# A change to a kernel

A Trainium2 kernel in Tile. Each change is traced through the code before it is run; then its result is given, and at the end why.

## The inputs

From the reference program:

~~~python
D_MODEL = 1024
BATCH = 1
SEQ = 2048
DEPTH = 1
DEC_BATCH = 8
DEC_SEQ = 4
PAST_LEN = 16384
PAGE_SIZE = 128
D_MIX = D_MODEL
W_A = D_MIX // 2
W_B = D_MIX - W_A
H_A = 8
HD_A = W_A // H_A
CONV_W = 4
LRU_C = 8.0
S5_GROUP = 16
G_B = W_B // S5_GROUP
N_S5 = 64
D_FF = 4 * D_MODEL
ALPHA = (2.0 * DEPTH) ** 0.25
BETA = (8.0 * DEPTH) ** -0.25
LN_EPS = 1e-5
kernel_name = "hymba_rglru_s5_deepnorm_adaln_step"
~~~

The reference program's inputs, by name, type and shape:

~~~text
x_prompt: float32 [1, 2048, 1024]
x_sample: float32 [8, 4, 1024]
state_conv: float32 [1, 8, 3, 512]
state_rglru_h: float32 [1, 8, 512]
state_s5_re: float32 [1, 8, 32, 64]
state_s5_im: float32 [1, 8, 32, 64]
c_prompt: float32 [1, 1024]
c_sample: float32 [8, 1024]
ada_w: float32 [1, 1024, 6144]
ada_b: float32 [1, 6144]
in_proj: float32 [1, 1024, 1536]
conv_w: float32 [1, 4, 512]
conv_b: float32 [1, 512]
rg_wr: float32 [1, 8, 64, 64]
rg_br: float32 [1, 8, 64]
rg_wi: float32 [1, 8, 64, 64]
rg_bi: float32 [1, 8, 64]
rg_lam: float32 [1, 512]
s5_a_re: float32 [1, 32, 64]
s5_a_im: float32 [1, 32, 64]
s5_log_dt: float32 [1, 32]
s5_b_re: float32 [1, 32, 64, 16]
s5_b_im: float32 [1, 32, 64, 16]
s5_c_re: float32 [1, 32, 16, 64]
s5_c_im: float32 [1, 32, 16, 64]
s5_d: float32 [1, 32, 16]
glu_w: float32 [1, 512, 512]
glu_b: float32 [1, 512]
out_proj: float32 [1, 1024, 1024]
ln1_g: float32 [1, 1024]
ln1_b: float32 [1, 1024]
mlp_w1: float32 [1, 1024, 4096]
mlp_b1: float32 [1, 4096]
mlp_w2: float32 [1, 4096, 1024]
mlp_b2: float32 [1, 1024]
ln2_g: float32 [1, 1024]
ln2_b: float32 [1, 1024]
~~~

## The kernel

This version passes the check below. Parts that the changes do not touch are left out, as marked.

~~~python
import math
from contextlib import ExitStack
import concourse.bass as bass
import concourse.tile as tile
from concourse import mybir
from concourse.masks import make_identity
from concourse._compat import with_exitstack
F32 = mybir.dt.float32
F32R = mybir.dt.float32r
I32 = mybir.dt.int32
AF = mybir.ActivationFunctionType
ALU = mybir.AluOpType
PSUM = bass.MemoryType.PSUM
DRAM = bass.MemoryType.DRAM
P = 128
D = 1024
KD = D // P
TP = 2048
NS, JS = 8, 4
TS = NS * JS
T = TP + TS
FF = 4096
G, NST, KC = 32, 64, 16
L = 8
NCH = TP // L
NC2 = NCH + 2 * NS
ALPHA = 2.0 ** 0.25
EPS = 1e-5
MAGIC = 12582912.0
@with_exitstack
def trunk(ctx: ExitStack, tc: tile.TileContext, *args):
    nc = tc.nc
    a = dict(zip(_INS, args[: len(_INS)]))
    outs = args[len(_INS):]
    (o_yp, o_ys, o_cp, o_hp, o_srp, o_sip, o_cs, o_hs, o_srs, o_sis) = outs
    V, S, Q, PE, SP = nc.vector, nc.scalar, nc.gpsimd, nc.tensor, nc.sync
    def tt(eng, out, in0, in1, op):
        return eng.tensor_tensor(out=out, in0=in0, in1=in1, op=op)
    def mul(eng, out, x, y):
        return tt(eng, out, x, y, ALU.mult)
    def add(eng, out, x, y):
        return tt(eng, out, x, y, ALU.add)
    def sub(eng, out, x, y):
        return tt(eng, out, x, y, ALU.subtract)
    def ts(eng, out, in0, s1, s2=None, op0=ALU.mult, op1=ALU.add):
        if s2 is None:
            eng.tensor_scalar(out, in0, s1, None, op0)
        else:
            eng.tensor_scalar(out, in0, s1, s2, op0, op1)
    def stt(out, in0, s, in1, op0=ALU.mult, op1=ALU.add):
        return V.scalar_tensor_tensor(out, in0, s, in1, op0, op1)
    def act(out, in_, f, **kw):
        return S.activation(out, in_, f, **kw).ins
    def f32(ap):
        return ap.bitcast(F32)
    def after_all(firsts, thens):
        for x in thens:
            for y in firsts:
                tc.add_manual_dep(x, y.name, mybir.DependencyInfo(mybir.DependencyClass.NoSync,
                                                                  mybir.DependencyReason.DATA), reason="table order")
    def split(hi, lo, src, eng):
        act(hi, src, AF.Copy)
        return sub(eng, lo, src, f32(hi))
    cst = ctx.enter_context(tc.tile_pool(name="cst", bufs=1))
    dr = ctx.enter_context(tc.tile_pool(name="dr", bufs=1, space=DRAM))
    def ctile(shape, nm, dt=F32):
        return cst.tile(shape, dt, tag=nm, name=nm)
    def dtile(shape, nm):
        return dr.tile(shape, F32, tag=nm, name=nm)
    Hd = dtile([KD, P, T], "Hd")
    Ud = dtile([4, L, P, NC2], "Ud")
    Yd = dtile([4, L, P, NC2], "Yd")
    Gd = dtile([4, P, T], "Gd")
    Xd = dtile([4, P, T], "Xd")
    Nd = dtile([KD, P, T], "Nd")
    Od = {g: dtile([4, 4, P, 704], f"Od{g}") for g in (1, 2)}
    Cd = dtile([2, 2, KD, P, 348], "Cd")
    BCd = dtile([4, P, 2, 8, P], "BCd")
    Td = dtile([240, 512], "Td")
    ident = ctile([P, P], "ident")
    make_identity(nc, ident)
    rowsA = [("ada_b", 48)]
    rowsB = [("mlp_b1", 32), ("conv_w", 16), ("conv_b", 4), ("rg_br", 4), ("rg_bi", 4), ("rg_lam", 4), ("glu_b", 4),
             ("mlp_b2", 8), ("ln1_g", 8), ("ln1_b", 8)]
    vec = {}
    mods = ctile([P, 48, 9], "mods")
    sc1p = ctile([P, KD, 9], "sc1p")
    cT = ctile([P, KD, 32], "cT")
    V.memset(cT, 0.0)
    sel = ctile([P, 2, 9], "sel")
    for n in range(2):
        add(V, sel[:, n, :], ident[:, 64 * n:64 * n + 9], ident[:, 64 * n + 32:64 * n + 41])
    ada_w = a["ada_w"][0]
    SH1, SC1, G1, SH2, SC2, G2 = [mods[:, 8 * i:8 * i + 8, :] for i in range(6)]
    xp = a["x_prompt"][0]
    xs = a["x_sample"].rearrange("s j d -> (s j) d")
    inw = a["in_proj"][0]
    xst = {}
    def rpool(name, bufs=1):
        return tc.tile_pool(name=name, bufs=bufs, side="right", reuse_waits="tile")
    def lpool(name, bufs=1):
        return tc.tile_pool(name=name, bufs=bufs, reuse_waits="tile")
    def bank(name, bufs=1):
        return tc.tile_pool(name=name, bufs=bufs, space=PSUM, reuse_waits="tile")
    psum = ctx.enter_context(bank("ps"))
    def ptile(shape, tag, nm):
        return psum.tile(shape, F32, tag=tag, name=nm, bufs=2)
    rp = ctx.enter_context(lpool("rp"))
    def raw_tile(nm):
        return rp.tile([P, D], F32, tag="raw", name=nm, bufs=3)
    stage = [raw_tile]
    last_pair = [None]
    wpa = ctx.enter_context(lpool("wpa"))
    wpb_cm = lpool("wpb")
    wpb = wpb_cm.__enter__()
    def wslot(nm, which, pool, bufs=5):
        return pool.tile([P, D], F32R, tag="w" + which, name=which + nm, bufs=bufs)
    def wpair(nm, src, eng, pool, view=None, scale=None, after_ins=None, hi_on_v=False):
        raw = stage[0]("r" + nm)
        with tc.issue_after(after_ins) if after_ins is not None else ExitStack():
            last_pair[0] = SP.dma_start(raw if view is None else view(raw), src).ins
        wh, wl = wslot(nm, "h", pool), wslot(nm, "l", pool)
        if scale is None:
            if hi_on_v:
                V.tensor_copy(wh, raw)
                sub(eng, wl, raw, f32(wh))
            else:
                split(wh, wl, raw, eng)
        else:
            ts(V, wh, raw, scale)
            stt(wl, raw, scale, f32(wh), ALU.mult, ALU.subtract)
        return wh, wl
    def by_k(t):
        return t.rearrange("p (k c) -> p k c", k=KD)
    def ada_load(sec, k, t):
        last_pair[0] = SP.dma_start(t, ada_w[k * P:(k + 1) * P, sec * D:(sec + 1) * D]).ins
        return t
    def ada_mm(pa, k, ws):
        for e, w in enumerate(ws):
            for n in range(2):
                q = 64 * n + 32 * e
                PE.matmul(pa[q:q + 32, :], cT[:, k + e, :], w[:, n * 512:n * 512 + 512], start=(k == 0),
                          stop=(k == KD - 2), tile_position=(0, q))
    def ada_fin(pa, sec):
        sb = raw_tile(f"adasb{sec}")[:, 0:512]
        V.tensor_copy(sb, pa)
        pm = ptile([P, 4, 2, 9], "C", f"pm{sec}")
        for k in range(4):
            PE.matmul(pm[:, k, :], sb[:, k * P:k * P + P], sel, start=True, stop=True)
        add(V, mods[:, sec * 8:sec * 8 + 8, :].rearrange("p (n k) s -> p k n s", n=2), pm,
            vec["ada_b"][:, sec * 8:sec * 8 + 8].rearrange("p (n k) -> p k n", n=2).unsqueeze(3).to_broadcast([P, 4, 2, 9]))
    def load_w(m, eng, pool, after_ins=None):
        wh, wl = wpair(f"win{m}", inw[:, m * P:m * P + P].rearrange("(k p) c -> p k c", p=P), eng, pool, by_k,
                       after_ins=after_ins)
        return by_k(wh), by_k(wl)
    RAW_GATE = (6, 7)
    GLU_BANKS, OUT_BANKS = "AB", "DB"
    def small(nm, n=4):
        return ctile([P, n], nm)
# ... lines 160 to 166 left out
    def rg_consts():
        z = small("z")
        ez = small("ez")
        s0 = small("s0")
        s1 = small("s1")
        lam = vec["rg_lam"]
        ts(V, z, lam, -1.0, None, ALU.mult)
# ... lines 174 to 177 left out
        mul(V, s0, s0, ez)
        mul(V, s1, s0, s0)
        acc = small("spacc")
        ts(V, acc, s1, 2.0 / 19.0, 2.0 / 17.0)
        for d in (15, 13, 11, 9, 7, 5, 3, 1):
            mul(V, acc, acc, s1)
            ts(V, acc, acc, 2.0 / d, None, ALU.add)
        mul(V, acc, acc, s0)
# ... lines 186 to 189 left out
    def rg_tile(rg, nm, tag, dt=F32, bufs=1, w=288):
        return rg.tile([P, 4, w], dt, tag=tag, name=nm, bufs=bufs)
    def rg_weights(rg):
        wgh = rg.tile([P, 2, 4, P], F32R, tag="wgh", name="wgh")
        wgl = rg.tile([P, 2, 4, P], F32R, tag="wgl", name="wgl")
        wgr = rg.tile([P, 2, 4, P], F32, tag="xc", name="wgr", bufs=2)
        Q.memset(wgr, 0.0)
        for g, key in enumerate(("rg_wr", "rg_wi")):
# ... lines 198 to 201 left out
        sct = rg.tile([24, 512], F32, tag="rr", name="sct")
        SP.dma_start(sct, a["state_conv"][0].rearrange("s w f -> (s w) f"))
        sht = rg.tile([8, 512], F32, tag="gi", name="sht")
# ... lines 205 to 209 left out
        xas = rg.tile([P, 4, NS, 7], F32, tag="xas", name="xas")
        V.tensor_copy(xas[:, :, :, 0:3], pst[:, :, 0:24].rearrange("p f (s w) -> p f s w", w=3))
        h0s = rg.tile([P, 4, NS], F32, tag="h0s", name="h0s")
        V.tensor_copy(h0s, pst[:, :, 24:32])
        rgs.update(wgh=wgh, wgl=wgl, xas=xas, h0s=h0s, h=None)
    def rg_conv(rg, pi):
        last = pi == 7
# ... lines 217 to 243 left out
    def rg_gates(rg, pi):
# ... lines 245 to 259 left out
        if pi:
            after_all(rgs[pi - 1]["root"], sig)
        b.update(rr=rr, gi=gi, th=th, sig=sig)
    def rg_scan(rg, pi):
        b = rgs[pi]
# ... lines 265 to 280 left out
        if last:
            a0 = rr[:, :, npr:n].rearrange("p f (s j) -> p f s j", j=JS)[:, :, :, 0]
            b0 = gi[:, :, npr:n].rearrange("p f (s j) -> p f s j", j=JS)[:, :, :, 0]
            t8 = rg.tile([P, 4, NS], F32, tag="t8", name="t8")
# ... lines 285 to 290 left out
        hp = rg.tile([P, 4], F32, tag="hp", name=f"hp{pi}", bufs=2)
# ... lines 292 to 298 left out
        yh = pool.tile([P, 4, 288], F32R, tag="yah", name=f"yah{pi}")
        yl = pool.tile([P, 4, 288], F32R, tag="yal", name=f"yal{pi}")
        split(yh[:, :, :n], yl[:, :, :n], gt[:, :, :n], Q)
        b["ya"] = (yh, yl)
    with lpool("ab") as ab:
        def halves(nm):
            return [(ab.tile([P, 4, 288], F32R, tag="hh", name=f"{nm}h{q}", bufs=4),
                     ab.tile([P, 4, 288], F32R, tag="hl", name=f"{nm}l{q}", bufs=4)) for q in range(2)]
        def proj(w, hs, nt, nm):
            wh, wl = w
            acc = ptile([P, 288], "A", nm)
            for k in range(KD):
                hh, hl = hs[k // 4]
                kk = k % 4
                PE.matmul(acc[:, :nt], wh[:, k, :], hh[:, kk, :nt], start=(k == 0), stop=False)
                PE.matmul(acc[:, :nt], wh[:, k, :], hl[:, kk, :nt], start=False, stop=False)
                PE.matmul(acc[:, :nt], wl[:, k, :], hh[:, kk, :nt], start=False, stop=(k == KD - 1))
            return acc
        def piece(hb):
            return hb * 256, 256 + (TS if hb == 7 else 0)
        u_out = {}
        WX = V, Q, Q, Q
        XB, WB = 4, 4
        def load_x(hb):
            xst[hb] = []
            for i in range(2):
                x = f32(wslot(f"x{hb}_{i}", "lh"[i], wpb))
                with tc.issue_after(u_out[hb - XB] if hb > 4 else last_pair[0]):
                    last_pair[0] = SP.dma_start(x, xp[hb * 256 + i * P:hb * 256 + i * P + P, :]).ins
                xst[hb].append(x)
        def make_h(hb):
            t0, nt = piece(hb)
            hfs = [ab.tile([P, 4, 288], F32, tag="hf", name=f"hf{hb}_{q}", bufs=2) for q in range(2)]
# ... lines 332 to 375 left out
        BARE = 2
        free = iter(["hh", "hl"] * 4)
        def early_tile(nm):
            return ab.tile([P, 4, 288], F32, tag=next(free), name=nm, bufs=4).rearrange("p f t -> p (f t)")[:, 0:D]
# ... lines 380 to 390 left out
        for nm, rows in (("A", rowsA), ("B", rowsB)):
            n = sum(r for _, r in rows)
            rt = ab.tile([P, 4, 288], F32, tag="hf", name="rt" + nm, bufs=2)[:, 0, 0:P]
# ... lines 394 to 399 left out
        def ada_early(sec, tile_):
            pa = ptile([P, 512], "D", f"pa{sec}")
            for k in range(0, KD, 2):
                ada_mm(pa, k, [ada_load(sec, k + e, tile_(f"ada{sec}_{k + e}")) for e in range(2)])
                for _ in range(2):
                    if vjobs:
                        S.dma_start(*vjobs.pop(0))
            return pa
        def vec_fin(nm):
            rt, rows, n = vec.pop(nm)
            ps = ptile([P, P], "C", "vps" + nm)
            PE.transpose(ps[:, :n], rt[:n, :], ident[:n, :n])
            vt = ctile([P, n], "vec" + nm)
            V.tensor_copy(vt, ps[:, :n])
            o = 0
            for key, r in rows:
                vec[key] = vt[:, o:o + r]
                o += r
# ... lines 418 to 435 left out
        def put_u(hb, m, xb, shift=None):
            ncc = 32 + (16 if hb == 7 else 0)
            if shift is not None:
                ts(V, xb[:, :, 0:32], xb[:, :, 0:32], shift, None, ALU.add)
            u_out[hb] = SP.dma_start(Ud[m, :, :, hb * 32:hb * 32 + ncc].rearrange("j p c -> p j c"), xb[:, :, :ncc]).ins
        for hb in range(8):
# ... lines 442 to 449 left out
            for m in range(4):
# ... lines 451 to 456 left out
                else:
                    xb = ab.tile([P, L, 48], F32, tag="stg", name=f"xb{hb}_{m}", bufs=4)
# ... lines 459 to 463 left out
                if hb >= BARE:
                    put_u(hb, m, xb)
            if not hb:
                ada_fin(pa0, 0)
                rg_consts()
        pair, s5_fin = s5r
        def load_h(hb):
            t0, nt = piece(hb)
            hs = halves(f"b{hb}")
            for q in range(2):
                hh, hl = hs[q]
                hf = ab.tile([P, 4, 288], F32, tag="hf", name=f"hg{hb}_{q}", bufs=2)
# ... lines 476 to 491 left out
        RG_AT = 5
        PAIR_U = [2.0 * i for i in range(16)] + [99]
        for hb in range(8):
# ... lines 495 to 503 left out
                gate_ps[0] = lambda nm: ptile([P, 512], "B", nm)
# ... lines 505 to 511 left out
            for m in range(8):
# ... lines 513 to 517 left out
                st = ab.tile([P, 384], F32, tag="stg", name=f"st{hb}_{m}", bufs=4)
# ... lines 519 to 525 left out
                        pa = ptile([P, 512], "D", f"pa{sec}")
# ... lines 527 to 532 left out
    AG = ctile([P, KD], "AG")
    AB = ctile([P, KD, 9], "AB")
# ... lines 535 to 545 left out
    def rstd_of(pool, mv, nm, np_):
        r = pool.tile([P, 1], F32, tag="rstd", name=nm, bufs=2)[:np_]
        v = pool.tile([P, 1], F32, tag="rvar", name=nm + "v", bufs=2)[:np_]
        t = pool.tile([P, 1], F32, tag="rtmp", name=nm + "t", bufs=2)[:np_]
        ts(V, v, mv[:, 1:2], EPS, None, ALU.add)
        V.tensor_scalar(t.bitcast(I32), v.bitcast(I32), 1, None, ALU.arith_shift_right)
        V.tensor_scalar(r.bitcast(I32), t.bitcast(I32), -1.0, 1597463007.0, ALU.mult, ALU.add)
        ts(V, v, v, -0.5, None, ALU.mult)
        for _ in range(3):
            stt(t, r, v, r, ALU.mult, ALU.mult)
            stt(r, t, 1.5, r, ALU.add, ALU.mult)
        return r
    HW = 348
    p5 = []
    last_w = [None]
    groups = [(0, 696, 348), (696, 692, 346), (1388, 660, 346)]
    NCK = FF // P // 2
    h2 = {}
    def h2_tile(pool, nm, gidx, n):
        h2[nm] = [pool.tile([P, 4, n * HW], F32R, tag=f"h2{nm}{x}", name=f"h2{nm}{x}{gidx}") for x in "hl"]
    def affine(x, ks, gidx, on_v=False):
# ... lines 567 to 578 left out
    def sums(ra, rb, w):
        a1, a2, b1, b2 = ra[..., :w], ra[..., w:], rb[..., :w], rb[..., w:]
        sub(V, a1, a2, a1)
        sub(V, a2, b2, a2)
        sub(V, b2, b2, a1)
        sub(V, b1, b1, b2)
    def h2_put(nm, kk, o, x, eng):
        n = x.shape[-1]
        ks = kk if isinstance(kk, int) else slice(*kk)
        split(h2[nm][0][:, ks, o:o + n], h2[nm][1][:, ks, o:o + n], x, eng)
    def first_rows(kk, hs, tile_):
        g0, npr, w = groups[0]
        rr = []
        for h in hs:
            r = tile_(f"nf{kk}_{h}_{len(hs)}")[:, :2 * w]
            last_w[0] = SP.dma_start(r, Nd[4 * h + kk, :, g0:g0 + 2 * w]).ins
            affine(r.unsqueeze(1), (4 * h + kk,), 0, len(hs) == 1)
            rr.append(r)
        return rr
    def first_h(tile_):
        w = groups[0][2]
        for nm, n in (("b1", 1), ("t13", 2), ("t42", 2)):
            h2_tile(p5r, nm, 0, n)
        for kk in range(4):
            ra, rb = first_rows(kk, (0, 1), tile_)
            h2_put("b1", kk, 0, ra[:, :w], Q)
            sums(ra, rb, w)
            h2_put("t13", kk, 0, ra, Q)
            h2_put("t42", kk, 0, rb, V)
    def first_b2(tile_):
        h2_tile(p5[0], "b2", 0, 2)
        for kk in range(4):
            rb, = first_rows(kk, (1,), tile_)
            h2_put("b2", kk, 0, rb, V if kk % 2 else Q)
    def stage_h(gidx, kk, tile_):
        g0, npr, w = groups[gidx]
        n = 2 * w
        rr = []
        for h in range(2):
            r = tile_(f"nh{gidx}_{kk}_{h}")[:, :n]
            with tc.issue_after(last_w[0]):
                SP.dma_start(r, Nd[4 * h + kk, :, g0:g0 + n])
            affine(r.unsqueeze(1), (4 * h + kk,), gidx)
            rr.append(r)
        Bd = Od[gidx]
        SP.dma_start(Bd[0, kk, :, :w], rr[0][:, :w])
        SP.dma_start(Bd[1, kk, :, :n], rr[1])
        sums(rr[0], rr[1], w)
        SP.dma_start(Bd[2, kk, :, :n], rr[0])
        SP.dma_start(Bd[3, kk, :, :n], rr[1])
    def conv_h(gidx, tile_):
        w = groups[gidx][2]
        for i, nm in enumerate(("b1", "b2", "t13", "t42")):
            h2_tile(p5[0] if nm == "b2" else p5r, nm, gidx, 2 if i else 1)
        e = 0
        for nm, i, o in (("b1", 0, 0), ("b2", 1, 0), ("b2", 1, w), ("t42", 3, 0), ("t13", 2, 0), ("t42", 3, w),
                         ("t13", 2, w)):
            for kk in (0, 2):
                x = tile_(f"h{nm}{gidx}_{o}_{kk}")[:, :2 * w].rearrange("p (k t) -> p k t", k=2)
                with tc.issue_after(last_w[0]):
                    SP.dma_start(x, Od[gidx][i, kk:kk + 2, :, o:o + w].rearrange("k p t -> p k t"))
                h2_put(nm, (kk, kk + 2), o, x, CE[gidx - 1][e])
            e += 1
            yield
    CE = (Q, V, Q, Q, Q, V, V), (Q, V, Q, Q, Q, V, V)
    w1, w2 = a["mlp_w1"][0], a["mlp_w2"][0]
    turn4 = {"s": 0, "r": 0}
    SLOTS, RAWS = ["hhhhhs"], ["ltltltltl"]
    def quad(kind, nm):
        pat = (SLOTS if kind == "s" else RAWS)[0]
        x = pat[turn4[kind] % len(pat)]
        turn4[kind] += 1
        t = p5[0].tile([P, D], F32R, tag="slot" + x, name=nm, bufs=1 if x == "s" else 4) if x in "st" else wslot(nm, x, wpa)
        return t if kind == "s" else f32(t)
    def w_load(t, src):
        with ExitStack() as es:
            if last_w[0] is not None:
                es.enter_context(tc.issue_after(last_w[0]))
            last_w[0] = SP.dma_start(t, src).ins
    def operand(nm, v):
        t = quad("s", nm)
        hi, lo = (t[:, 512 * i:512 * i + 512].rearrange("p (a b) -> p a b", a=v.shape[1]) for i in range(2))
        split(hi, lo, v, Q)
        return hi, lo
    def order_of(gidx, c):
        if c:
            return "a11", "a12", "s2", "s1", "s3", "s4", "a22"
        return ("a11", "a12", "s4", "s2", "s1", "s3", "a22") if gidx else ("a11", "s2", "s1", "s3", "a22", "a12", "s4")
    def weights(gidx, c):
        nm = f"{gidx}_{c}"
        r = []
        for h in range(2):
            t = stage[0](f"rw1{h}_{nm}").rearrange("p (k c) -> p k c", k=4)
            w_load(t, w1[512 * h:512 * h + 512, c * 256:c * 256 + 256].rearrange("(k p) c -> p k c", p=P))
            r.append(t)
        a11, a21 = r[0][:, :, 0:P], r[0][:, :, P:2 * P]
        a12, a22 = r[1][:, :, 0:P], r[1][:, :, P:2 * P]
        at = {"a11": a11, "a12": a12, "a22": a22, "s1": a21, "s2": a11, "s3": a21, "s4": a12}
        ops, led = {}, False
        for key in order_of(gidx, c):
            if key[0] == "s" and not led:
                led = True
                add(V, a21, a21, a22)
                sub(V, a11, a21, a11)
            if key == "s3":
                sub(V, a21, a22, a11)
            elif key == "s4":
                sub(V, a12, a12, a11)
            ops[key] = operand(f"w1{key}_{nm}", at[key])
        return ops
    def weights2(gidx, c):
        r = []
        for f in range(2):
            t = stage[0](f"rw2{f}_{gidx}_{c}")
            w_load(t, w2[(2 * c + f) * P:(2 * c + f) * P + P, :])
            r.append(t)
        return [[operand(f"w2{f}{s_}_{gidx}_{c}", r[f][:, 512 * s_:512 * s_ + 512].unsqueeze(1)) for f in range(2)]
                for s_ in range(2)]
    p4_cm = lpool("p4")
    p4 = p4_cm.__enter__()
    turns = {}
    def rot(tags, nm):
        turns[tags] = turns.get(tags, -1) + 1
        return ptile([P, 512], tags[turns[tags] % len(tags)], nm)
    gate_ps[0] = lambda nm: rot(GLU_BANKS, nm)
    ya_pool[0] = p4
    rg_scan(rg, 1)
    def glu_in(pi):
        last = pi == 7
        npr = 256
        n = npr + (TS if last else 0)
        c0, ncp = pi * 32, 32
        ncc = ncp + (16 if last else 0)
        if pi:
            gy = p4.tile([P, 4, 288], F32, tag="gy", name=f"gy{pi}")
        else:
            gy = raw_tile("gy0").rearrange("p (f t) -> p f t", f=4)
        for f in range(4):
            SP.dma_start(gy[:, f, :npr].rearrange("p (i c) -> p i c", i=L),
                         Yd[f, :, :, c0:c0 + ncp].rearrange("i p c -> p i c"))
        if last:
            Q.tensor_copy(gy[:, :, npr:n], ysm)
        if pi:
            gyh = p4.tile([P, 4, 288], F32R, tag="gyh", name=f"gyh{pi}")
            gyl = p4.tile([P, 4, 288], F32R, tag="gyl", name=f"gyl{pi}")
        else:
            gyh, gyl = (wslot("gy0", x, wpb).rearrange("p (f t) -> p f t", f=4) for x in "hl")
        split(gyh[:, :, :n], gyl[:, :, :n], gy[:, :, :n], Q)
        return gy, gyh, gyl
    gy0 = glu_in(0)
    gw = []
    for k in range(2):
        wh, wl = wpair(f"glu{k}", a["glu_w"][0][2 * k * P:2 * k * P + 2 * P, :].rearrange("(k p) c -> p k c", p=P), V, wpa,
                       lambda t: t.rearrange("p (k c) -> p k c", k=2))
        gw.append((wh.rearrange("p (k c) -> p k c", k=2), wl.rearrange("p (k c) -> p k c", k=2)))
    hgb = p4.tile([P, 4], F32, tag="hgb", name="hgb")
    ts(V, hgb, vec["glu_b"], 0.5, None, ALU.mult)
    wo = []
    for k in range(KD):
        wo.append(wpair(f"wo{k}", a["out_proj"][0][k * P:k * P + P, :], V if k < 4 else Q, wpa if k < 3 else wpb,
                        scale=0.5 if k >= 4 else None, hi_on_v=k < 4))
    def g1_rows(dst, col, np_):
        g1x = raw_tile(f"g1x{np_}").rearrange("p (k t) -> p k t", k=KD)
        if col == 0:
            V.tensor_copy(g1x, G1[:, :, 0:1].to_broadcast([P, KD, P]))
        else:
            for k in range(KD):
                V.tensor_copy(g1x[:, k, :TS].rearrange("p (s j) -> p s j", j=JS),
                              G1[:, k, 1:9].unsqueeze(2).to_broadcast([P, NS, JS]))
        for half in range(2):
            pr = ptile([P, 4, P], "C", f"g1p{np_}_{half}")[:np_]
            for q in range(4):
                PE.transpose(pr[:, q, :], g1x[:, half * 4 + q, :np_], ident)
            act(dst[:np_, half * 512:half * 512 + 512], pr.rearrange("p q t -> p (q t)"), AF.Copy)
    ys = raw_tile("ysmp")[:, :512].rearrange("p (f i h s) -> p f i h s", f=4, i=L, h=2)
    ysm = p4.tile([P, 4, TS], F32, tag="ysm", name="ysm")
# ... lines 755 to 758 left out
    def glu_block(pi):
# ... lines 760 to 763 left out
        yh = p4.tile([P, 4, 288], F32R, tag="ybh", name=f"ybh{pi}", bufs=2)
        yl = p4.tile([P, 4, 288], F32R, tag="ybl", name=f"ybl{pi}", bufs=2)
# ... lines 766 to 791 left out
    def out_block(pi, ya, yb):
        t0 = pi * 256
        tiles = ([(256, TS, True)] if pi == 7 else []) + [(0, P, False), (P, P, False)]
        for ti, (o, w, smp) in enumerate(tiles):
# ... lines 796 to 798 left out
            if smp:
# ... lines 800 to 808 left out
                os_ = p4.tile([P, D], F32, tag="res", name="os")
            for half in range(2):
# ... lines 811 to 826 left out
                stt(xt[:w, hs], xt[:w, hs], ALPHA, ac[:w, :])
            work = lambda *x, at=(pi, ti, xt, w, smp, t0 + o): norm(*at, *x)
            if pi == 7 and ti in DEFER:
                deferred.append(work)
            else:
                work(p4)
    DEFER = (1, 2)
    deferred = []
    def norm(pi, ti, xt, w, smp, t, pool):
        st = pool.tile([P, 2, 6], F32, tag="st5", name=f"st_{pi}_{ti}", bufs=2)
        mv = pool.tile([P, 2], F32, tag="mv5", name=f"mv_{pi}_{ti}", bufs=2)
# ... lines 838 to 846 left out
        else:
            nT = pool.tile([P, D], F32, tag="res", name=f"nT{pi}_{ti}").rearrange("p (k t) -> p k t", k=KD)
# ... lines 849 to 855 left out
    def state_out():
        for nm, src, n in (("h", hout, 36), ("c", cout, 108)):
            pst = ptile([P, P], "C", "pst" + nm)[:n]
            PE.transpose(pst, src.rearrange("p f i -> p (f i)"), ident)
            ho = p4.tile([P, P], F32, tag="o" + nm, name="o" + nm)[:n]
# ... lines 861 to 871 left out
    g1r = p4.tile([P, D], F32, tag="g1r", name="g1r")
    g1_rows(g1r, 0, P)
    rg_conv(rg, 2)
    for pi in range(8):
# ... lines 876 to 879 left out
        if pi == 7:
# ... lines 881 to 883 left out
            def spare(tags, bufs, n):
                it = iter(tags * 3)
                return lambda nm: p4.tile([P, n], F32, tag=next(it), name=nm, bufs=bufs)
            stage[0] = spare(("ybh", "ybl"), 2, D)
            SLOTS[0] = "hl"
            wts = weights(0, 0)
            turn4["s"] = 4
            SLOTS[0] = "hhhhhs"
            stage[0] = spare(("gy", "gyh", "gyl"), 1, 2 * HW)
            first_h(stage[0])
# ... lines 894 to 904 left out
    with lpool("p5") as p5_:
        p5.append(p5_)
        acc = p5_.tile([P, 4, 4, HW], F32, tag="acc", name="acc")
        PRODUCTS = (("a11", "b11", True, (0,)), ("s1", "t1", False, (2, 3)), ("a12", "b21", False, (0,)),
                    ("s2", "t2", True, (2,)), ("s4", "b22", False, (2,)), ("s3", "t3", True, (3,)),
                    ("a22", "t4", True, (1,)))
        def block(q):
            return acc[:, 2 * q:2 * q + 2].rearrange("p a j t -> p (a j) t")
        def mlp1(gidx, c, wts=None):
            g0, npr, w = groups[gidx]
            ops = wts or weights(gidx, c)
            nm = f"{gidx}_{c}"
            hid = [p5_.tile([P, 2, HW], F32, tag="hid", name=f"hid{q}_{nm}", bufs=8) for q in range(2)]
            hid = [t[:, :, :w] for t in hid]
            def prod(key, rt, o, on=None):
                ps = rot(M1_BANKS, f"m1{key}_{nm}")[:, :w] if on is None else on
                wh, wl = ops[key]
                hh, hl = h2[rt]
                for k in range(4):
                    for i, (x, h) in enumerate(((wh, hh), (wh, hl), (wl, hh))):
                        PE.matmul(ps, x[:, k, :], h[:, k, o:o + w], start=(on is None and k + i == 0),
                                  stop=(k == 3 and i == 2), skip_group_check=on is not None)
                return ps
            def vt(v):
                return p5r.tile([P, HW], F32, tag="v", name=f"{v}_{nm}", bufs=3)[:, :w]
            def bias(f):
                return vec["mlp_b1"][:, 2 * c + f:2 * c + f + 1]
            def square(v, on_act=False):
                if on_act:
                    act(v, v, AF.Relu)
                    act(v, v, AF.Square)
                else:
                    stt(v, v, 0.0, v, ALU.max, ALU.mult)
            def put(f, q, ps, s):
                v = hid[q][:, f, :]
                stt(v, ps, bias(f), s, ALU.add, ALU.add)
                square(v, SQA[2 * f + q])
            s1, u2, u4 = vt("s1"), vt("u2"), vt("u4")
            v01, v10 = hid[1][:, 0, :], hid[0][:, 1, :]
            x = p5_s = None
            for key in order_of(gidx, c):
                if key == "a11":
                    x = prod(key, "b1", 0)
                    act(s1, x, AF.Copy)
                elif key == "a12":
                    put(0, 0, prod(key, "b2", 0), s1)
                elif key == "s2":
                    prod(key, "t42", w, x)
                    act(u2, x, AF.Copy)
                elif key == "s1":
                    p5_s = prod(key, "t13", 0)
                    add(V, u4, p5_s, u2)
                    if gidx and not c:
                        add(V, v01, v01, u4)
                        square(v01, SQA[1])
                elif key == "s3":
                    prod(key, "t13", w, x)
                    act(u2, x, AF.Copy)
                    put(1, 1, p5_s, u2)
                elif key == "s4":
                    ps = prod(key, "b2", w)
                    if gidx and not c:
                        act(v01, ps, AF.Identity, bias=bias(0))
                    else:
# ... lines 969 to 975 left out
        def behind(key, nm):
            return tc.issue_after(lows[nm]) if key in BEH else ExitStack()
        def part(nm, v):
            hh = p5_.tile([P, 2, HW], F32R, tag="hidh", name="h" + nm, bufs=PB)[:, :, :v.shape[2]]
            hl = p5_.tile([P, 2, HW], F32R, tag="hidl", name="l" + nm, bufs=PB)[:, :, :v.shape[2]]
            lows[nm.split('_', 1)[1]] = split(hh, hl, v, V).ins
            return hh, hl
        def mlp2_seven(gidx, c0, hids, steps=None):
            g0, npr, w = groups[gidx]
            pairs = []
            for i in range(0, len(hids), 2):
                av = {}
                for key, c, h in (("a11", 0, 0), ("a21", 0, 1), ("a22", 1, 1), ("a12", 1, 0)):
                    t = stage[0](f"q{key}_{gidx}_{c0 + i}").rearrange("p (f d) -> p f d", f=2)
                    r0 = 2 * (c0 + i + c) * P
                    w_load(t, w2[r0:r0 + 2 * P, 512 * h:512 * h + 512].rearrange("(f p) d -> p f d", p=P))
                    av[key] = t
                pairs.append((f"{gidx}_{c0 + i}", av, {"b11": hids[i][0], "b12": hids[i][1], "b21": hids[i + 1][0],
                                                       "b22": hids[i + 1][1]}))
            def lead(av, key, dst, x, y, op=sub):
                op(V, av[dst], av[x], av[y])
                av[key] = av[dst]
            def tail(bv, key, dst, x, y):
                sub(V, bv[dst], bv[x], bv[y])
                bv[key] = bv[dst]
            def prepare(l, nm, av, bv):
                if l == "s1":
                    with behind("s1", nm):
                        lead(av, "s1", "a21", "a21", "a22", add)
                    with behind("t1", nm):
                        tail(bv, "t1", "b12", "b12", "b11")
                elif l == "s2":
                    with behind("s2", nm):
                        lead(av, "s2", "a11", "s1", "a11")
                    with behind("t2", nm):
                        tail(bv, "t2", "t1", "b22", "t1")
                elif l == "s4":
                    with behind("s4", nm):
                        lead(av, "s4", "a12", "a12", "s2")
                elif l == "s3":
                    with behind("s3", nm):
                        lead(av, "s3", "s1", "a22", "s2")
                    with behind("t3", nm):
                        tail(bv, "t3", "b11", "t2", "b11")
                elif l == "a22":
                    with behind("t4", nm):
                        tail(bv, "t4", "b21", "b21", "t2")
            taken = [c0 > 0] * 4
            banks = None
            for l, r, grows, to in PRODUCTS:
                rs = []
                for nm, av, bv in pairs:
                    prepare(l, nm, av, bv)
                    rs.append(part(f"{r}_{nm}", bv[r]))
                fresh = not (grows and banks)
                if not grows:
                    ps = [rot(M2_BANKS, f"m2{l}_{gidx}_{c0}_{b}")[:, :w] for b in range(4)]
                else:
# ... lines 1034 to 1036 left out
                for s_ in range(2):
                    for n, ((nm, av, bv), (hh, hl)) in enumerate(zip(pairs, rs)):
                        wh, wl = operand(f"w2{l}{s_}_{nm}", av[l][:, :, 256 * s_:256 * s_ + 256])
                        for jj in range(2):
                            js = slice(jj * P, jj * P + P)
                            for f in range(2):
                                for e, (x, h) in enumerate(((wh, hh), (wh, hl), (wl, hh))):
                                    PE.matmul(ps[2 * s_ + jj], x[:, f, js], h[:, f, :], start=(fresh and n + f + e == 0),
                                              stop=(n == len(pairs) - 1 and f + e == 3), skip_group_check=not fresh)
                    for b in (2 * s_, 2 * s_ + 1):
                        for q in to:
# ... lines 1048 to 1056 left out
        def finish(gidx, av, r, k, t, n):
            np_ = max(0, min(n, groups[gidx][1] - t))
            if np_:
                act(av[:, :np_], av[:, :np_], AF.Identity, scale=G2[:, k, 0:1], bias=AB[:, k, 0:1])
            if np_ < n:
                sv = av[:, np_:n].rearrange("p (s j) -> p s j", j=JS)
                mul(V, sv, sv, G2[:, k, 1:9].unsqueeze(2).to_broadcast([P, NS, JS]))
                add(V, sv, sv, AB[:, k, 1:9].unsqueeze(2).to_broadcast([P, NS, JS]))
            stt(av, r, AG[:, k:k + 1], av)
        def mlp2_plain(gidx, sts, t0, n, ahead=None):
            g0, npr, w = groups[gidx]
            ops = [(wh, hh[:, f, t0:t0 + n], hl[:, f, t0:t0 + n]) for wh, (hh, hl) in sts for f in range(2)]
            for dt_ in (0, 4, 1, 5, 2, 6, 3, 7):
                ds_ = slice(dt_ % 4 * P, dt_ % 4 * P + P)
                if ahead:
                    ahead.pop(0)()
                ps = rot("AB" if t0 else "ABCD", f"m2_{gidx}_{t0}_{dt_}")
                for i, (wh, hh, hl) in enumerate(ops):
                    xh, xl = wh[dt_ // 4][i % 2]
                    PE.matmul(ps[:, :n], xh[:, 0, ds_], hh, start=(i == 0), stop=False)
                    PE.matmul(ps[:, :n], xh[:, 0, ds_], hl, start=False, stop=False)
                    PE.matmul(ps[:, :n], xl[:, 0, ds_], hh, start=False, stop=(i == len(ops) - 1))
                for q in range(2):
                    lo, hi = max(t0, q * w), min(t0 + n, q * w + w)
                    mid = min(hi, npr)
                    if lo < hi:
                        av = block(q)[:, dt_, lo - q * w:mid - q * w]
                        if dt_ in ON_ACT[t0 > 0] and mid - lo > P:
                            ft = p5r.tile([P, HW], F32, tag="v", name=f"ft_{t0}_{dt_}", bufs=3)[:, :mid - lo]
                            act(ft, ps[:, lo - t0:mid - t0], AF.Copy, scale=G2[:, dt_, 0:1])
                            add(Q, av, av, ft)
                        else:
                            stt(av, ps[:, lo - t0:mid - t0], G2[:, dt_, 0:1], av)
                    if mid < hi:
                        t32 = p5_.tile([P, NS, JS], F32, tag="t32", name=f"t32_{dt_}", bufs=2)
                        mul(V, t32, ps[:, mid - t0:hi - t0].rearrange("p (s j) -> p s j", j=JS),
                            G2[:, dt_, 1:9].unsqueeze(2).to_broadcast([P, NS, JS]))
                        av = block(q)[:, dt_, mid - q * w:hi - q * w].rearrange("p (s j) -> p s j", j=JS)
                        add(V, av, av, t32)
        def spill(gidx):
            w = groups[gidx][2]
            for i in (0, 2, 3, 1):
                k = 4 * (i % 2)
                SP.dma_start(Cd[gidx, i // 2, k:k + 4, :, :w].rearrange("k p t -> p k t"), acc[:, i, :, :w])
        def ln2(gidx, q, o, w, gb, last=False, ends=((0, 0), (0, 0)), banks="CC"):
            g0, npr, hw = groups[gidx]
            t = q * hw + o
            if gidx == 2:
                y = quad("r", f"y5_{gidx}{q}_{o}")
                src = block(q)[:, :, o:o + w]
            else:
                y = raw_tile(f"y5_{gidx}{q}_{o}")
                src = y.rearrange("p (k t) -> p k t", k=KD)[:, :, :w]
                res = p5_.tile([P, D], F32, tag="res", name=f"n5_{gidx}{q}_{o}").rearrange("p (k t) -> p k t", k=KD)[:, :, :w]
# ... lines 1111 to 1115 left out
            with tc.high_priority():
                st = p5_.tile([P, 2, 6], F32, tag="st5", name=f"st5_{gidx}{q}_{o}", bufs=2)
# ... lines 1118 to 1125 left out
                mv = p5_.tile([P, 2], F32, tag="mv5", name=f"mv5_{gidx}{q}_{o}", bufs=2)
                V.bn_aggr(mv[:w], st[:w])
                rs = p5_.tile([P, 1], F32, tag="rs5", name=f"rs5_{gidx}{q}_{o}", bufs=2)[:w]
# ... lines 1129 to 1134 left out
                hv = p5_.tile([P, 2], F32, tag="hv5", name=f"hv5_{gidx}{q}_{o}", bufs=2)[:w]
# ... lines 1136 to 1138 left out
                if not last:
                    nm = p5_.tile([P, 1], F32, tag="nm5", name=f"nm5_{gidx}{q}_{o}", bufs=2)[:w]
# ... lines 1141 to 1147 left out
                        act(y[:w, hs], pts[half][:w, :], AF.Identity, scale=rs, bias=nm)
            if last:
                return
            n = min(w, npr - t)
            for i, hs in enumerate((slice(0, 512), slice(512, D))):
                mul(V if ends[i][0] else Q, y[:w, hs], y[:w, hs], gb[0][:w, hs])
                add(V if ends[i][1] else Q, y[:w, hs], y[:w, hs], gb[1][:w, hs])
            SP.dma_start(o_yp[0, g0 + t:g0 + t + n, :], y[:n, :])
            if n < w:
                SP.dma_start(o_ys.rearrange("s j d -> (s j) d"), y[n:w, :])
        def ln2_rows(gidx):
            gb = []
            for key in ("ln2_g", "ln2_b"):
                t = raw_tile(f"{key}{gidx}")
                src = a[key]
                SP.dma_start(t, bass.AP(tensor=src.tensor, offset=src.offset, ap=[[0, P], [1, D]]))
                gb.append(t)
            return gb
        BEH = ("s4", "t3", "t4")
        SQA = (0, 1, 1, 1)
        PB = 3
        M1_BANKS, M2_BANKS, X_BANKS = "ADB", "CD", "ABAB"
        LATE = range(2, 14, 2)
        STAGE = range(4, 12)
        epst = sel[:, 0, 0:1]
        V.memset(epst, EPS)
        stage[0] = lambda nm: quad("r", nm)
        nxt = weights(0, 1)
        parts_ = iter("hlhl")
        first_b2(lambda nm: f32(p5_.tile([P, 2, HW], F32R, tag="hid" + next(parts_), name=nm, bufs=PB)).rearrange("p f t -> p (f t)"))
        late = []
        DEFC = 0
        for gidx in range(3):
            c0 = 0
            while c0 < NCK - 2 * (gidx == 2):
                hids = []
                for c in range(c0, min(c0 + 4, NCK - 2 * (gidx == 2))):
                    hids.append(mlp1(gidx, c, wts))
                    wts, nxt = nxt, None
                    if c == DEFC:
                        while deferred:
                            deferred.pop(0)(p5_)
                    if late and c in LATE:
                        q, o = late.pop(0)
                        if gb is None:
                            gb = ln2_rows(gidx - 1)
                        ln2(gidx - 1, q, o, min(P, groups[gidx - 1][2] - o), gb)
                    if not gidx and c in STAGE:
                        i = STAGE.index(c)
                        stage_h(1 + i // 4, i % 4, raw_tile)
                steps = None
                if gidx < 2 and c == NCK - 1:
                    steps = conv_h(gidx + 1, raw_tile)
                mlp2_seven(gidx, c0, hids, steps)
                if steps:
                    wts = weights(gidx + 1, 0)
                    for _ in steps:
                        pass
                    spill(gidx)
                c0 += len(hids)
            late = [(q, o) for q in range(2) for o in range(0, groups[gidx][2], P)]
            gb = None
        hids = [mlp1(2, c) for c in (NCK - 2, NCK - 1)]
        g0, npr, w = groups[2]
        sts = []
        for i, tag in enumerate(("b1", "t42")):
            h2_tile(p5r, tag, 3, 1 if i == 0 else 2)
            hh, hl = (t.rearrange("p k t -> p (k t)")[:, :4 * w].rearrange("p (f t) -> p f t", f=2) for t in h2[tag])
            for q in range(2):
                split(hh[:, :, q * w:q * w + w], hl[:, :, q * w:q * w + w], hids[i][q], V)
            sts.append((weights2(2, NCK - 2 + i), (hh, hl)))
            SLOTS[0] = "slll"
            turn4["s"] = 0
        def fin_row(k):
            r = raw_tile(f"na{k}")[:, :2 * w]
            SP.dma_start(r, Nd[k, :, g0:g0 + 2 * w])
            for q in range(2):
                finish(2, block(q)[:, k, :w], r[:, q * w:q * w + w], k, q * w, w)
        rows = [lambda k=k: fin_row(k) for k in (0, 4, 1, 5, 2, 6, 3, 7)]
        PARTS = ((0, 436, ((0, 116), (116, 115), (231, 115), (346, 90))), (436, 256, ((564, 128), (436, 128))))
        ON_ACT = (), (0, 4)
        VV, VQ, QQ = (1, 1), (1, 0), (0, 0)
        ENDS = (VQ, VQ), (QQ, QQ), (VQ, VQ), (QQ, QQ), (VQ, VV), None
        LT_BANKS = "CC", "DD", "CC", "DD", "AB", "CC"
        for e, (t0, n, tiles) in enumerate(PARTS):
            mlp2_plain(2, sts, t0, n, rows if e == 0 else None)
            if e == 0:
                gb = ln2_rows(2)
            for i, (o, m) in enumerate(tiles):
                q = o // w
                ln2(2, q, o - q * w, m, gb, e == len(PARTS) - 1 and i == len(tiles) - 1, ENDS[4 * e + i],
                    LT_BANKS[4 * e + i])
def expf(V, ts, stt, tt, small, out, x, n):
    kf = small("ex_k", n)
    r = small("ex_r", n)
    p = small("ex_p", n)
    ts(V, r, x, -87.0, 88.0, ALU.max, ALU.min)
    ts(V, kf, r, 1.4426950408889634, MAGIC)
    ts(V, kf, kf, -MAGIC, None, ALU.add)
    stt(r, kf, -0.693359375, r)
    stt(r, kf, 2.12194440054690581e-4, r)
    coef = [1.0 / 5040, 1.0 / 720, 1.0 / 120, 1.0 / 24, 1.0 / 6, 0.5, 1.0, 1.0]
    ts(V, p, r, coef[0], coef[1])
    for c in coef[2:]:
        tt(V, p, p, r, ALU.mult)
        ts(V, p, p, c, None, ALU.add)
    ki = small("ex_i", n).bitcast(I32)
    ts(V, kf, kf, 127.0, 8388608.0, ALU.add, ALU.mult)
    V.tensor_copy(ki, kf)
    tt(V, out, p, ki.bitcast(F32), ALU.mult)
def s5(ctx, nc, tc, a, outs, rpool, ps, ident, scratch, o):
    V, S, Q, PE, SP = nc.vector, nc.scalar, nc.gpsimd, nc.tensor, nc.sync
    mul, add, sub, ts, stt, act, f32, split, tt = (o[k] for k in (
        "mul", "add", "sub", "ts", "stt", "act", "f32", "split", "tt"))
    (o_yp, o_ys, o_cp, o_hp, o_srp, o_sip, o_cs, o_hs, o_srs, o_sis) = outs
    Ud, Yd, BCd, Td = scratch
    W = 48
    last = o["last"]
    def load(out, in_):
        with tc.issue_after(last[0]):
            SP.dma_start(out, in_)
    PB = slice(32, 48)
    GB = slice(0, 32)
    top, bot = slice(0, 64), slice(64, 128)
    def tp(shape, nm):
        return ps(shape, "C", nm)
    def yp(shape, nm):
        return ps(shape, "B", nm)
    sc = ctx.enter_context(rpool("s5c"))
    def keep(shape, nm):
        return sc.tile(shape, F32, tag=nm, name=nm)
    rho = keep([P, 16], "rho")
    A4r = keep([P, 32], "A4r")
    A4i = keep([P, 32], "A4i")
    H0 = keep([P, 8, 32], "H0")
    H0w = keep([P, 8, 32], "H0w")
    VS = keep([P, 8, 32], "VS")
    FIN = keep([P, 2, 16], "FIN")
    Es = keep([P, 16, 2, 16], "Es")
    def turn(eng, E, f0, f1, w):
        src = E[:, :, :, 0:w]
        sh = list(src.shape)
        mul(eng, f0, src, E[:, :, 0:1, w - 1:w].to_broadcast(sh))
        mul(eng, f1, src, E[:, :, 1:2, w - 1:w].to_broadcast(sh))
        sub(eng, E[:, :, 0, w:2 * w], f0[:, :, 0], f1[:, :, 1])
        add(eng, E[:, :, 1, w:2 * w], f0[:, :, 1], f1[:, :, 0])
    with rpool("s5b") as pool:
        def one(shape, nm, dt=F32):
            return pool.tile(shape, dt, tag=nm, name=nm)
        def slot(shape, nm, i):
            return pool.tile(shape, F32, tag=f"slot{i}", name=nm)
        def small(nm, n=W):
            return one([P, n], "s5" + nm)
        rw = slot([W, 3, P], "rw", 0)
        for i, key in enumerate(("s5_a_re", "s5_a_im")):
# ... lines 1303 to 1341 left out
        PR = one([P, 9, W], "PR")
        PI = one([P, 9, W], "PI")
# ... lines 1344 to 1349 left out
        for w in (1, 2, 4):
            br = PR[:, w:w + 1, :].to_broadcast([P, w, W])
            bi = PI[:, w:w + 1, :].to_broadcast([P, w, W])
            lo, hi = slice(1, 1 + w), slice(1 + w, 1 + 2 * w)
            mul(V, t0[:, :w], PR[:, lo], br)
            mul(V, t1[:, :w], PI[:, lo], bi)
            sub(V, PR[:, hi], t0[:, :w], t1[:, :w])
            mul(V, t0[:, :w], PR[:, lo], bi)
            mul(V, t1[:, :w], PI[:, lo], br)
            add(V, PI[:, hi], t0[:, :w], t1[:, :w])
        mul(V, rho, mag[:, PB], mag[:, PB])
        mul(V, rho, rho, rho)
# ... lines 1362 to 1385 left out
        for dst, key in ((Br, "s5_b_re"), (Bi, "s5_b_im")):
# ... lines 1387 to 1404 left out
        for dst, s0, half, sg, src in ((Q1, 7, top, 1, PR), (Q1, 7, bot, 1, PI), (Q2, 7, top, -1, PI),
                                       (Q2, 7, bot, 1, PR), (R1, 1, top, 1, PR), (R1, 1, bot, -1, PI),
                                       (R2, 1, top, -1, PI), (R2, 1, bot, -1, PR)):
# ... lines 1408 to 1410 left out
        CT = []
        for i, key in enumerate(("s5_c_re", "s5_c_im")):
# ... lines 1413 to 1435 left out
        for i, key in enumerate(("state_s5_re", "state_s5_im")):
# ... lines 1437 to 1440 left out
        for src, dst in ((sr, H0), (sw, H0w)):
# ... lines 1442 to 1448 left out
        for b in range(4):
            gs = slice(8 * b, 8 * b + 8)
            Bx = slot(shp, f"Bx{b}", 0)
            CA = slot(shp, f"CA{b}", 1)
            tm = slot(shp, f"tm{b}", 2)
            def pb(q):
                return q[:, gs, :].unsqueeze(3).to_broadcast(shp)
            def kb(q):
                return q.unsqueeze(2).to_broadcast(shp)
# ... lines 1458 to 1497 left out
    def pt_(shape, nm, tag, dt=F32, bufs=1):
        return pool.tile(shape, dt, tag=tag, name=nm, bufs=bufs)
    def pair(p, spare):
        b, q = divmod(p, 4)
        g0 = 2 * q
        U = pt_([P, 2, NC2], f"U{p}", "U", bufs=2)
# ... lines 1504 to 1506 left out
        M = pt_([P, 2, 2, P], f"M{p}", "M", bufs=2)
# ... lines 1508 to 1510 left out
        SP.dma_start(Tf, bass.AP(tensor=td.tensor, offset=td.offset, ap=[[512, P], [16 * 512, 8], [1, 32]]))
        E = pt_([P, 2, NCH], f"E{p}", "E", bufs=2)
# ... lines 1513 to 1597 left out
_INS = ["x_prompt", "x_sample", "state_conv", "state_rglru_h", "state_s5_re", "state_s5_im", "c_prompt", "c_sample",
# ... lines 1599 to 1601 left out
_OUTS = [((1, 2048, 1024), "float32"), ((8, 4, 1024), "float32"), ((1, 1, 3, 512), "float32"),
# ... lines 1603 to 1605 left out
def kernel(**inputs):
# ... lines 1607 to 1613 left out
    for name in _INS:
        v = _np.ascontiguousarray(inputs[name])
        arrays[f"in_{name}_dram"] = v
        args.append(nc.dram_tensor(f"in_{name}_dram", v.shape, _mybir.dt.from_np(v.dtype), kind="ExternalInput").ap())
    for i, (shape, dtype) in enumerate(_OUTS):
        dt = _mybir.dt.from_np(_np.dtype(dtype))
        args.append(nc.dram_tensor(f"out_{i}_dram", shape, dt, kind="ExternalOutput").ap())
# ... lines 1621 to 1625 left out
~~~

## The check

Each version is built for the chip and then run in the instruction-level simulator with its race detector on. The run must end, and the outputs must be finite and agree with the reference within bounds. A version can fail by a data race, a semaphore race, a deadlock, NaN or inf, wrong values, a read of memory that it has not written, or a refusal by the build. The simulator fills memory that was never written with NaN and refuses most reads of bytes that still belong to an earlier tile. Tile gives a tile its slot at its first write; tiles of one tag take their slots in the order in which the code first writes them, while other ready work may be reordered; a deadlock over slots is found when the kernel is built.

## Change 1, to the kernel above

~~~diff
--- before.py
+++ after.py
@@ -77,6 +77,7 @@
     Cd = dtile([2, 2, KD, P, 348], "Cd")
     BCd = dtile([4, P, 2, 8, P], "BCd")
     Td = dtile([240, 512], "Td")
+    W1d = dr.tile([16, 7, P, D], F32, tag="W1d", name="W1d")
     ident = ctile([P, P], "ident")
     make_identity(nc, ident)
     rowsA = [("ada_b", 48)]
@@ -643,29 +644,41 @@
     CE = (Q, V, Q, Q, Q, V, V), (Q, V, Q, Q, Q, V, V)
     w1, w2 = a["mlp_w1"][0], a["mlp_w2"][0]
     turn4 = {"s": 0, "r": 0}
-    SLOTS, RAWS = ["hhhhhs"], ["ltltltltl"]
+    SLOTS, RAWS, READY = ["hhhhhs"], ["ltltltltl"], "hhhhhs"
+    turn4["c"] = 0
+    KEYS = ("a11", "a12", "a22", "s1", "s2", "s3", "s4")
     def quad(kind, nm):
-        pat = (SLOTS if kind == "s" else RAWS)[0]
+        pat = READY if kind == "c" else (SLOTS if kind == "s" else RAWS)[0]
         x = pat[turn4[kind] % len(pat)]
         turn4[kind] += 1
         t = p5[0].tile([P, D], F32R, tag="slot" + x, name=nm, bufs=1 if x == "s" else 4) if x in "st" else wslot(nm, x, wpa)
-        return t if kind == "s" else f32(t)
+        return f32(t) if kind == "r" else t
     def w_load(t, src):
         with ExitStack() as es:
             if last_w[0] is not None:
                 es.enter_context(tc.issue_after(last_w[0]))
             last_w[0] = SP.dma_start(t, src).ins
-    def operand(nm, v):
+    def both(t, n):
+        return [t[:, 512 * i:512 * i + 512].rearrange("p (a b) -> p a b", a=n) for i in range(2)]
+    def operand(nm, v, keep=None):
         t = quad("s", nm)
-        hi, lo = (t[:, 512 * i:512 * i + 512].rearrange("p (a b) -> p a b", a=v.shape[1]) for i in range(2))
+        hi, lo = both(t, v.shape[1])
         split(hi, lo, v, Q)
+        if keep is not None:
+            SP.dma_start(keep, f32(t))
         return hi, lo
+    def kept(nm, src, n):
+        t = quad("c", nm)
+        w_load(f32(t), src)
+        return both(t, n)
     def order_of(gidx, c):
         if c:
             return "a11", "a12", "s2", "s1", "s3", "s4", "a22"
         return ("a11", "a12", "s4", "s2", "s1", "s3", "a22") if gidx else ("a11", "s2", "s1", "s3", "a22", "a12", "s4")
     def weights(gidx, c):
         nm = f"{gidx}_{c}"
+        if gidx:
+            return {key: kept(f"w1{key}_{nm}", W1d[c, KEYS.index(key)], 4) for key in order_of(gidx, c)}
         r = []
         for h in range(2):
             t = stage[0](f"rw1{h}_{nm}").rearrange("p (k c) -> p k c", k=4)
@@ -684,7 +697,7 @@
                 sub(V, a21, a22, a11)
             elif key == "s4":
                 sub(V, a12, a12, a11)
-            ops[key] = operand(f"w1{key}_{nm}", at[key])
+            ops[key] = operand(f"w1{key}_{nm}", at[key], W1d[c, KEYS.index(key)])
         return ops
     def weights2(gidx, c):
         r = []
~~~

### Trace

1. Hunks in order.
 - `W1d` is a new DRAM tile `[16, 7, P, D]` in pool `dr`.
 - `READY = "hhhhhs"` and `turn4["c"] = 0` are new, along with `KEYS` (seven names).
 - `quad` gains kind "c", which draws from `READY` with its own counter. Kinds "s" and "c" return F32R, and "r" returns an F32 view.
 - `both` factors out the hi/lo halves of a `[P, D]` tile.
 - `operand` gains `keep`, a store of the tile on the SP queue.
 - `kept` loads a tile with `w_load`, on the chain of `last_w`.
 - `weights` returns seven `kept` tiles when `gidx` is nonzero. In group 0 it passes `W1d[c, index]` as `keep`.
 - Tags touched: "wh" (5 slots in `wpa`) and "slots" (1 slot in `p5`). The "r" tags get fewer draws.

2. Are the bytes of `W1d` written before they are read, under the same index? `weights(0, 0)` runs at `pi == 7`, `weights(0, 1)` is `nxt`, and `mlp1(0, c)` makes c = 2 to 15. Each call walks all seven keys of `order_of` and stores at `KEYS.index(key)`. Groups 1 and 2 read `W1d[c, KEYS.index(key)]` for c up to 15. The order of keys differs between groups, but the index comes from the name. The values do not depend on the order: s1 = a21+a22, s2 = s1-a11, s3 = a22-s2, s4 = a12-s2, and the raw ones are split before they are overwritten. `W1d` is a tile, so its store and load are tracked. This closes.

3. Shapes and dtypes. `W1d[c, i]` is `[128, 1024]` fp32, and `f32(t)` is `[128, 1024]`. Both sides of each DMA are fp32, so no cast is asked of the SP queue; the Trainium skill (DMA page) allows casts only on the GpSimd queue. `both(t, 4)` gives `[P, 4, 128]` halves, as `operand` does with `v.shape[1] == 4`. The stored bits were already produced by F32R writes, so a copy returns the same operand. This closes on values; whether the builder objects to an F32R matmul operand written through an F32 view is not shown.

4. `weights(0, 0)` runs before `p5` has an entry. `SLOTS[0] = "hl"` keeps `quad("s")` inside `wpa`, and kind "c" is drawn only for group 1 onward, when `p5[0]` exists. Closed by `p5.append(p5_)`.

5. Do seven loads into six slots stall the SP queue at a group change? `weights(1, 0)` draws h h h h h s h. The seventh load needs the a11 tile released by `mlp1(1, 0)`, which needs h2 "b1" from `conv_h`. Its loads carry `tc.issue_after(last_w[0])`. If `conv_h` still had its "b1" step to run after `weights(gidx + 1, 0)`, its loads would follow that seventh load and form a cycle. How many steps `mlp2_seven` takes is in lines left out. Left open.

6. The counters. Before the change every w1 and w2 operand drew from `turn4["s"]`. After it, the w1 tiles of groups 1 and 2 draw from `turn4["c"]`. Does any place depend on the phase of "s"? The tail does: `weights2(2, 14)` draws four operands with `SLOTS[0] = "hhhhhs"`. Then `SLOTS[0] = "slll"` and `turn4["s"] = 0`, and `weights2(2, 15)` draws s, l, l, l. The "slots" tag has `bufs=1`.

7. Count the draws up to that point.
 - `turn4["s"] = 4` is set after `weights(0, 0)`.
 - `weights(0, 1..15)`: 15 × 7 = 105.
 - `mlp2_seven` with four hids: 7 products × 2 values of `s_` × 2 pairs = 28. Groups 0 and 1 make four calls each: 224.
 - Group 2 covers c = 0 to 13: three calls of 28 and one with a single pair, 14, giving 98.
 - New total: 4 + 105 + 224 + 98 = 431, and 431 mod 6 = 5.

8. The old total adds the w1 draws: group 1, 16 × 7 = 112; group 2, 14 × 7 = 98, plus 14 for `mlp1(2, 14)` and `mlp1(2, 15)`. That is 224, giving 655, and 655 mod 6 = 1. The old first four draws are positions 1 to 4, all "h", so the "s" slot was free for the second call.

9. The new first four draws are positions 5, 0, 1, 2: s, h, h, h. So `weights2(2, 14)` puts its operand for `s_` = 0, f = 0 in the only "slots" slot. The next draw, `weights2(2, 15)` for `s_` = 0, f = 0, asks for the same slot.

10. Can the first tile be released before the second is written? `mlp2_plain` builds `ops` from both entries of `sts`. At `dt_` = 0, `wh[0][0]` of entry 0 is the first tile and `wh[0][0]` of entry 1 is the second, in one accumulation group. The first tile is read again for `dt_` = 1, 2, 3, and again in the second trip over `PARTS`. Its release depends on that last read. The Trainium skill (TensorE page) states that MATMULs run in program order, so those later reads stand behind the `dt_` = 0 matmul that needs the second tile. Its PSUM tags also have only two buffers each, so the groups cannot run ahead without end. The second tile's `act(hi, ...)` waits for the release, and the release waits for matmuls behind that write. This is a cycle.

11. Could draws in the lines left out of `mlp2_seven` move the phase? They would be the same before and after. The old tail needs four draws without "s", so its phase is 0 or 1. The change subtracts 224, which is 2 mod 6, giving phase 4 (h s h h) or 5 (s h h h). Both windows hold an "s", and all four tiles live through both `PARTS`. The finding does not rest on the unseen lines.

12. Other places. The `READY` stream reuses "wh" and "slots" beside the "s" stream. In the steady loops both are written and read in code order, so a tile's predecessor in its tag is read earlier on PE; no cycle arises from that sharing. The "r" draws fall by two per w1 chunk. In the tail "l" has five slots, three held by operands, and two remain for staging. The `keep` stores only read the slot and delay its reuse until they end.

13. Weighing. The data path through `W1d` holds by name and value. Step 5 is possible but rests on unseen lines. Step 10 holds on every schedule: a one-buffer tag is asked for a second tile while the first is needed to the end. The forecast is a slot deadlock, found when the kernel is built.

Verdict before the run: it deadlocks (chance of passing: 4 in 100).

### Result

The version deadlocked.

~~~text
DeadlockException: Deadlock detected!
Tile w200_2_15_22376 (needed by I-22377, InstActivation from kernel.py::53) is waiting for a slot of tag 'slots' of pool 'p5' (bufs=1); all of that tag's slots are held by w200_2_14_22354.
Tile m2_2_436_0_22704 (needed by I-22705, InstMatmult from kernel.py::1089) is waiting for a slot of tag 'A' of pool 'ps' (bufs=2); all of that tag's slots are held by m2_2_0_0_22396, m2_2_0_2_22488.
Tile m2_2_436_6_22793 (needed by I-22794, InstMatmult from kernel.py::1089) is waiting for a slot of tag 'B' of pool 'ps' (bufs=2); all of that tag's slots are held by m2_2_436_4_22723, m2_2_436_5_22759.
If the tiles on a line above must be live at the same time, raise bufs= for their tag or give some of them another tag.
  line 1634, in kernel: with _tile.TileContext(nc, schedule_with_timeline_sim=True) as tc:
~~~

## Trying a fix

Steps 8 to 10 found it: `w200_2_14_22354` holds the only 'slots' buffer while `w200_2_15_22376` waits for it. The waits for 'A' and 'B' by `m2_2_436_0_22704` and `m2_2_436_6_22793` follow. The tail must set its own phase rather than inherit one.

~~~diff
--- before.py
+++ after.py
@@ -1222,4 +1222,5 @@
             gb = None
         hids = [mlp1(2, c) for c in (NCK - 2, NCK - 1)]
+        turn4["s"] = 0
         g0, npr, w = groups[2]
         sts = []
~~~

With the counter at 0, `weights2(2, 14)` draws h, h, h, h from five slots and `weights2(2, 15)` draws s, l, l, l, as in the passing kernel. The draw of raw tiles shifts phase by 64, but two "l" slots stay free for staging. The message names no group-change wait, so step 5 looks harmless. What remains is a check after scheduling that might object to F32R operands loaded through an F32 view. Chance of passing: 85 in 100.

The patched version passed the check.

The pass confirms that resetting `turn4["s"]` after the last `mlp1` calls removes the cycle; the patched version was not run on a chip. The patch cures the fault: the first operand of `weights2(2, 14)` now draws from tag "wh" and leaves the one "slots" buffer to `weights2(2, 15)`. It adds no ordering and gives up no part of the change: the w1 operands of groups 1 and 2 still come from `W1d`. The pass also covers the loads through an F32 view.

## Why change 1 failed

The rule comes from the code: `"slots"` has `bufs=1`, and two tiles of that tag cannot both live through `mlp2_plain`, which reads the operands of both `weights2` calls in both `PARTS`. Before the change nothing in the tail guarded this. The first call inherited its phase from every draw after `turn4["s"] = 4`, and the count fell where the next four draws were all "h". The change takes away 224 of those draws, so the first call draws "s" first.

On a chip. The build stops while the instructions are being ordered, so no program exists and nothing reaches a chip.

The trace in hindsight. The forecast was right. Steps 6 to 9 decided it: the totals 431 and 655 and their phases recount correctly, and the message names the predicted pair.

Step 10 is false in one link: "those later reads stand behind the `dt_` = 0 matmul". The skill page's order is that of issued matmuls, while Tile was still ordering them. The two PSUM buffers that the step also mentions close the cycle: unfinished groups of the first part hold both slots of tag A, so the second part's `dt_` = 0 group, which must read the first tile before its release, cannot start.

Step 5 rested on left-out lines. The message names no such wait, and the patched version passes with that code unchanged, so the doubt closes. The same pass settles step 3's question on F32 views.

To carry over. When a change adds draws to a shared rotating tag counter or takes draws away from it, recount its phase at every later place that assumes one, above all where a `bufs=1` tag is drawn again while its earlier tile is still needed.
